# A change to a kernel

A Trainium2 kernel in Tile. Each change is traced through the code before it is run; then its result is given, and at the end why.

## The inputs

From the reference program:

~~~python
D_MODEL = 1024
BATCH = 1
SEQ = 1024
DEPTH = 1
PLE_DIM = 256
CONV_HEADS = 8
CONV_HEAD_DIM = 64
CONV_WIDTH = CONV_HEADS * CONV_HEAD_DIM
CONV_K = 3
MLA_HEADS = 8
Q_LORA = 256
KV_LORA = 128
QK_NOPE = 64
QK_ROPE = 32
V_HEAD = 64
MLA_WIDTH = MLA_HEADS * V_HEAD
D_MIX = CONV_WIDTH + MLA_WIDTH
D_IN = 3 * CONV_WIDTH + Q_LORA + KV_LORA + QK_ROPE
D_FF = 2816
FFN_CONV_K = 3
Q_BLOCK = 128
ROPE_THETA = 10000.0
EPS = 1e-6
kernel_name = "hybrid_shortconv_mla_convffn_ple"
_first_inputs = setup_inputs
_narrow_inputs = setup_inputs
~~~

The reference program's inputs, by name, type and shape:

~~~text
x: float32 [1, 1024, 1024]
p: float32 [1, 1, 1024, 256]
norm_mix_g: float32 [1, 1024]
w_in: float32 [1, 1024, 1952]
conv_w: float32 [1, 3, 512]
q_norm_g: float32 [1, 256]
w_uq: float32 [1, 256, 768]
kv_norm_g: float32 [1, 128]
w_ukv: float32 [1, 128, 1024]
w_o: float32 [1, 1024, 1024]
norm_ffn_g: float32 [1, 1024]
w_up: float32 [1, 1024, 5632]
ffn_conv_w: float32 [1, 3, 5632]
ffn_conv_b: float32 [1, 5632]
w_down: float32 [1, 2816, 1024]
ple_norm_g: float32 [1, 1024]
w_ple_gate: float32 [1, 1024, 1024]
w_ple_proj: float32 [1, 256, 1024]
final_norm_g: float32 [1024]
~~~

## The kernel

This version passes the check below. Parts that the changes do not touch are left out, as marked.

~~~python
from contextlib import ExitStack
import concourse.bass as bass
import concourse.tile as tile
from concourse import mybir
from concourse._compat import with_exitstack
F32 = mybir.dt.float32
FR = mybir.dt.float32r
I32 = mybir.dt.int32
AF = mybir.ActivationFunctionType
ALU = mybir.AluOpType
AX = mybir.AxisListType
P = 128
S = 1024
D = 1024
H = 8
NC_ = D // P
NFF = 22
EPS = 1e-6
SCALE = 96.0 ** -0.5
DGROUPS = [3, 3, 3, 2]
POOLW = 256
ACTN = (0, 3, 6)
V_MIX, V_FFN, V_PLE, V_FIN, V_Q, V_KV, V_CW, V_FW, V_FB = 0, 8, 16, 24, 32, 34, 35, 47, 179
NV = 223
U_CONV, U_OC, U_OM, U_UP, U_GATE, U_PROJ = 0, 12, 16, 20, 64, 72
@with_exitstack
def tile_block(ctx, tc, xT, pT, wlat, wun, wdn, wuq, wukv, vecs, cst, out):
    nc = tc.nc
    mm = nc.tensor.matmul
    act = nc.scalar.activation
    tt = nc.vector.tensor_tensor
    ptt = nc.gpsimd.tensor_tensor
    stt = nc.vector.scalar_tensor_tensor
    ctx.enter_context(tc.manual_schedule(engines={mybir.EngineType.PE}))
    def pool(name, side, bufs=1):
        st = ExitStack()
        p = st.enter_context(tc.tile_pool(name=name, bufs=bufs, side=side, reuse_waits="tile"))
        return p, st.close
    const, const_done = pool("const", "left")
    wp, wp_done = pool("wp", "left", 2)
    tmp, tmp_done = pool("tmp", "left", 4)
    pst = ExitStack()
    ps = pst.enter_context(tc.tile_pool(name="ps", bufs=2, space=bass.MemoryType.PSUM, reuse_waits="tile"))
    ps_done = pst.close
    dram = ctx.enter_context(tc.tile_pool(name="dram", bufs=1, space=bass.MemoryType.DRAM))
    f = lambda t: t.bitcast(F32)
    HALF = [slice(0, 512), slice(512, 1024)]
    tpool = [tmp]
    def ft(dt=F32, shape=None):
        return tpool[0].tile(shape or [P, S], dt, name="tmp")
    def big():
        return ps.tile([P, S], F32, name="big")
    smallf = [lambda: ps.tile([P, 512], F32, name="small", bufs=4)]
    def small():
        return smallf[0]()
    def halves(p):
        return [p[:, s] for s in HALF]
    def pieces(acc):
        if isinstance(acc, list):
            return [(acc[i], HALF[i]) for i in range(2)]
        return [(acc, slice(0, S))]
    clock = [0.0]
    later = []
    def defer(us, fn):
        later.append((clock[0] + us, len(later), fn))
    def tick(us):
        clock[0] += us
        while True:
            due = [x for x in later if x[0] <= clock[0]]
            if not due:
                return
            x = min(due)
            later.remove(x)
            x[2]()
    def flush():
        while later:
            x = min(later)
            later.remove(x)
            x[2]()
    vec = const.tile([P, NV], F32, name="vec")
    nc.scalar.dma_start(out=vec, in_=vecs)
    ident = const.tile([P, P], F32, name="ident")
    ones = const.tile([P, 1], F32, name="ones")
    nc.vector.memset(ones, 1.0)
    eps = const.tile([P, 1], F32, name="eps")
    nc.vector.memset(eps, EPS)
    warm = const.tile([P, 1], F32, name="warm")
    act(out=warm, in_=eps, func=AF.Copy)
    onesr = const.tile([P, P], FR, name="onesr")
    nc.vector.memset(f(onesr), 1.0)
    def vc(i):
        return vec[:, i:i + 1]
    def load_raw(src, n=1024, eng=None):
        raw = wp.tile([P, n], F32, name="wraw", bufs=3)
        (eng or nc.sync).dma_start(out=raw, in_=src)
        return raw
    def load_unit(src, n=1024):
        raw = load_raw(src, n)
        wh = wp.tile([P, n], FR, name="whi")
        wl = wp.tile([P, n], FR, name="wlo")
        act(out=wh, in_=raw, func=AF.Copy)
        ptt(out=wl, in0=raw, in1=f(wh), op=ALU.subtract)
        return wh, wl
    def gemm(acc, wh, wl, xh, xl, first, last, sl=HALF, more=False):
        hv = acc if isinstance(acc, list) else halves(acc)
        for p, s in zip(hv, sl):
            mm(p, wh, xh[:, s], start=first, stop=False, skip_group_check=more)
        for p, s in zip(hv, sl):
            mm(p, wh, xl[:, s], start=False, stop=False, skip_group_check=more)
        for p, s in zip(hv, sl):
            mm(p, wl, xh[:, s], start=False, stop=last, skip_group_check=more)
        tick(0.00127 * sum(x.stop - x.start for x in sl))
    def blocks(acc, w, base, xh, xl, ks, n):
        for k in ks:
            c = slice((base + k) * P, (base + k) * P + P)
            gemm(acc, w[0][:, c], w[1][:, c], xh[k], xl[k], k == 0, k == n - 1)
    def unit_gemm(u, xh, xl, acc=None):
        w = load_unit(wun[u])
        acc = acc or big()
        blocks(acc, w, 0, xh, xl, range(8), 8)
        return acc
    def rsqrt(y, v, t):
        ts = nc.vector.tensor_scalar
        yi = y.bitcast(I32)
        ts(out=yi, in0=v.bitcast(I32), scalar1=1, scalar2=None, op0=ALU.logical_shift_right)
        ts(out=yi, in0=yi, scalar1=-1.0, scalar2=float(0x5F3759DF), op0=ALU.mult, op1=ALU.add)
        for _ in range(3):
            act(out=t, in_=y, func=AF.Square)
            stt(out=t, in0=t, scalar=-0.5, in1=v, op0=ALU.mult, op1=ALU.mult)
            stt(out=y, in0=t, scalar=1.5, in1=y, op0=ALU.add, op1=ALU.mult)
    def rbc(ss, dim, r, wait, then, gap=0.5, sh=None, sl=None):
        n = ss.shape[1]
        sh = sh or ft(FR)[:, 0:n]
        sl = sl or ft(FR)[:, 0:n]
        nc.vector.tensor_copy(out=sh, in_=ss)
        tt(out=sl, in0=ss, in1=f(sh), op=ALU.subtract)
        q = ft()[:, 0:n]
        parts = [slice(c, min(c + 512, n)) for c in range(0, n, 512)]
        def part(i):
            s = parts[i]
            p = small()[:, 0:s.stop - s.start]
            mm(p, onesr, sh[:, s], start=True, stop=False)
            mm(p, onesr, sl[:, s], start=False, stop=True)
            act(out=ss[:, s], in_=p, func=AF.Identity, scale=1.0 / dim, bias=eps)
            rsqrt(r[:, s], ss[:, s], q[:, s])
            if i + 1 < len(parts):
                defer(gap, lambda: part(i + 1))
            else:
                then(r)
        defer(wait, lambda: part(0))
    def rbc_last(sums, dim, then):
        n = sums[0].shape[1] // P
        p8 = small()
        for t in range(n):
            for i, ss in enumerate(sums):
                mm(p8[:, t:t + 1], ss[:, t * P:t * P + P], ones, start=i == 0, stop=i == len(sums) - 1)
        v, y, t = [const.tile([P, n], F32, name=m) for m in ("rv", "ry", "rt")]
        nc.vector.tensor_scalar(out=v, in0=p8[:, 0:n], scalar1=1.0 / dim, scalar2=EPS, op0=ALU.mult, op1=ALU.add)
        act(out=t, in_=v, func=AF.Sqrt)
        nc.vector.reciprocal(out=y, in_=t)
        stt(out=t, in0=y, scalar=-0.5, in1=y, op0=ALU.mult, op1=ALU.mult)
        tt(out=t, in0=t, in1=v, op=ALU.mult)
        stt(out=y, in0=t, scalar=1.5, in1=y, op0=ALU.add, op1=ALU.mult)
        p = small()[:, 0:n * P]
        for t in range(n):
            mm(p[:, t * P:t * P + P], y[:, t:t + 1].to_broadcast([P, P]), ident, start=True, stop=True)
        then(p)
    def conv3(src, w, bias):
        t = ft()
        if bias is None:
            act(out=t, in_=src, func=AF.Copy, scale=vc(w + 1))
        else:
            act(out=t, in_=src, func=AF.Identity, scale=vc(w + 1), bias=vc(bias))
        stt(out=t[:, 1:S], in0=src[:, 0:S - 1], scalar=vc(w), in1=t[:, 1:S], op0=ALU.mult, op1=ALU.add)
        stt(out=t[:, 0:S - 1], in0=src[:, 1:S], scalar=vc(w + 2), in1=t[:, 0:S - 1], op0=ALU.mult, op1=ALU.add)
        return t
    def split(src, hi, lo, eng=None):
        nc.scalar.copy(out=hi, in_=src)
        (eng or nc.gpsimd).tensor_tensor(out=lo, in0=src, in1=f(hi), op=ALU.subtract)
    def split_gain(x, g, hi, lo):
        act(out=hi, in_=x, func=AF.Copy, scale=g)
        stt(out=lo, in0=x, scalar=g, in1=f(hi), op0=ALU.mult, op1=ALU.subtract)
    def square_acc(ss, x, first, eng=None):
        if first:
            act(out=ss, in_=x, func=AF.Square)
        else:
            q = ft()[:, 0:x.shape[1]]
            act(out=q, in_=x, func=AF.Square)
            (eng or nc.gpsimd).tensor_tensor(out=ss, in0=ss, in1=q, op=ALU.add)
    def times(out_, acc, b):
        for p, s in pieces(acc):
            tt(out=out_[:, s], in0=p, in1=b[:, s], op=ALU.mult)
    latp, lat_done = pool("latp", "left")
    hp, h_done = pool("hp", "right")
    rawp, raw_done = pool("rawp", "right")
    qh = [latp.tile([P, S], FR, name=f"qh{i}") for i in range(2)]
    ql = [latp.tile([P, S], FR, name=f"ql{i}") for i in range(2)]
    kvh = latp.tile([P, S], FR, name="kvh")
    kvl = latp.tile([P, S], FR, name="kvl")
    T = latp.tile([P, S], F32, name="ropet")
    kth = [latp.tile([P, S], FR, name=f"kth{i}") for i in range(3)]
    ktl = [latp.tile([P, S], FR, name=f"ktl{i}") for i in range(3)]
    hh = [hp.tile([P, S], FR, name=f"hh{c}") for c in range(NC_)]
    hl = [hp.tile([P, S], FR, name=f"hl{c}") for c in range(NC_)]
    ss = rawp.tile([P, S], F32, name="ss")
# ... lines 206 to 208 left out
    for c in range(NC_):
        raw = load_raw(wlat[c], 448)
# ... lines 211 to 218 left out
        wh = wp.tile([P, 512], FR, name="whi")
        wl = wp.tile([P, 384], FR, name="wlo")
# ... lines 221 to 229 left out
        tt(out=wl, in0=raw[:, 0:384], in1=f(wh)[:, 0:384], op=ALU.subtract)
        tt(out=wh[:, 384:448], in0=raw[:, 384:448], in1=f(wh)[:, 448:512], op=ALU.subtract)
# ... lines 232 to 242 left out
    rawq = [rawp.tile([P, S], F32, name=f"rawq{i}") for i in range(2)]
    rawkv = rawp.tile([P, S], F32, name="rawkv")
    rawkr = rawp.tile([P, S], F32, name="rawkr")
    nc.vector.tensor_copy(out=rawq[0], in_=pq[0])
    nc.scalar.copy(out=rawq[1], in_=pq[1])
# ... lines 248 to 250 left out
        nc.scalar.copy(out=rawkv[:, s], in_=pkv[h])
        nc.scalar.copy(out=krt[64:128, s], in_=pkr[h][0:64])
        tt(out=rawkr[64:128, s], in0=pkr[h][64:128], in1=krt[64:128, s], op=ALU.add)
    def lat_norm(rows, dim, g, his, los):
        for i, t in enumerate(rows):
            square_acc(ss, t, i == 0)
        def then(r):
            for i, t in enumerate(rows):
                stt(out=t, in0=t, scalar=vc(g + i), in1=r, op0=ALU.mult, op1=ALU.mult)
                split(t, his[i], los[i])
        r = rawp.tile([P, S], F32, name="rbc")
        defer(14.0, lambda: rbc(ss, dim, r, 6.0, then, sh=kth[1], sl=kth[2]))
    r1 = [None]
    def lat_q():
        for t in rawq:
            ptt(out=t, in0=t, in1=r1[0], op=ALU.mult)
        lat_norm(rawq, 256, V_Q, qh, ql)
    def lat_kv():
        ptt(out=rawkv, in0=rawkv, in1=r1[0], op=ALU.mult)
        lat_norm([rawkv], 128, V_KV, [kvh], [kvl])
    def k_split(b, r, c, src):
        act(out=kth[b][r, c], in_=src, func=AF.Copy, scale=SCALE)
        stt(out=ktl[b][r, c], in0=src, scalar=SCALE, in1=f(kth[b])[r, c], op0=ALU.mult, op1=ALU.subtract)
    def lat_kr():
        tt(out=rawkr[64:128], in0=rawkr[64:128], in1=r1[0][64:128], op=ALU.mult)
        tt(out=rawkr[64:128], in0=rawkr[64:128], in1=T[64:128], op=ALU.mult)
        sw = ft()
        nc.scalar.copy(out=sw[64:96], in_=rawkr[96:128])
        nc.scalar.copy(out=sw[96:128], in_=rawkr[64:96])
        tt(out=sw[64:128], in0=sw[64:128], in1=rawkr[64:128], op=ALU.add)
        k_split(0, slice(64, 128), slice(0, S), sw[64:128])
        for i in range(1, 3):
            nc.vector.tensor_copy(out=kth[i][64:128], in_=f(kth[0])[64:128])
            nc.vector.tensor_copy(out=ktl[i][64:128], in_=f(ktl[0])[64:128])
    def set_r1(r):
        r1[0] = r
        defer(10, lat_q)
        defer(42, lat_kv)
        defer(80, lat_kr)
    rbc(ss, D, hp.tile([P, S], F32, name="rbc"), 6.0, set_r1)
    ycp, yc_done = pool("ycp", "left")
    yh, yl = [], []
    for b in range(4):
        pc = unit_gemm(U_CONV + 3 * b, hh, hl)
        t0 = ft()
        times(t0, pc, r1[0])
        pg = unit_gemm(U_CONV + 3 * b + 1, hh, hl)
        ptt(out=t0, in0=t0, in1=r1[0], op=ALU.mult)
        tt(out=t0, in0=pg, in1=t0, op=ALU.mult)
        t1 = conv3(t0, V_CW + 3 * b, None)
        ptt(out=t1, in0=t1, in1=r1[0], op=ALU.mult)
        pb = unit_gemm(U_CONV + 3 * b + 2, hh, hl)
        tt(out=t1, in0=pb, in1=t1, op=ALU.mult)
        a = ycp.tile([P, S], FR, name=f"ych{b}")
        z = ycp.tile([P, S], FR, name=f"ycl{b}")
# ... lines 306 to 313 left out
    YH = [yp.tile([P, S], FR, name=f"ymh{i}") for i in range(4)]
    YL = [yp.tile([P, S], FR, name=f"yml{i}") for i in range(4)]
    V = [atp.tile([P, H, P], FR, name=f"v{k}") for k in range(8)]
    kwh = atp.tile([P, 512], FR, name="kwh")
    kwl = atp.tile([P, 512], FR, name="kwl")
    raw = load_raw(wukv)
    vwh = atp.tile([P, 512], FR, name="vwh")
    vwl = atp.tile([P, 512], FR, name="vwl")
    nc.scalar.copy(out=vwh, in_=raw[:, 512:1024])
    ptt(out=vwl, in0=raw[:, 512:1024], in1=f(vwh), op=ALU.subtract)
    nc.scalar.copy(out=kwh, in_=raw[:, 0:512])
    ptt(out=kwl, in0=raw[:, 0:512], in1=f(kwh), op=ALU.subtract)
    def v_chunk(k):
        c = slice(k * P, k * P + P)
        p = small()
        mm(p, kvh[:, c], vwh, start=True, stop=False)
        mm(p, kvh[:, c], vwl, start=False, stop=False)
        mm(p, kvl[:, c], vwh, start=False, stop=True)
        p3 = p.rearrange("p (h v) -> p h v", v=64)
        nc.scalar.copy(out=V[k][:, :, 0:64], in_=p3)
        tt(out=V[k][:, :, 64:128], in0=p3, in1=f(V[k])[:, :, 0:64], op=ALU.subtract)
        tick(0.65)
    def k_pair(h, n):
        p = small()
        c = slice(h * 64, h * 64 + P)
        gemm([p], kwh[:, c], kwl[:, c], kvh, kvl, True, True, [HALF[n]])
        for i in range(2):
            k_split((h + i) % 3, slice(0, 64), HALF[n], p[i * 64:i * 64 + 64])
    uq = [None]
    def q_head(h, n):
        if h % 2 == 0 and n == 0:
            uq[0] = load_unit(wuq[h // 2], 512)
        if n == 0:
            qT[h] = [atp.tile([P, S], FR, name=m, bufs=2) for m in ("qth", "qtl")]
        p = small()
        s = HALF[n]
        wh, wl = uq[0]
# ... lines 351 to 354 left out
        tt(out=q, in0=p, in1=T[:, s], op=ALU.mult)
        split(q, qT[h][0][:, s], qT[h][1][:, s])
    qT = {}
    x1d = dram.tile([NC_, P, S], F32, name="x1d")
    oc = {}
    ow = {}
    def out_conv(d, ks):
        if d % 2 == 0 and ks[0] == 0:
            ow[d // 2] = load_unit(wun[U_OC + d // 2])
        if d not in oc:
            oc[d] = [small(), small()] if d == 7 else big()
        blocks(oc[d], ow[d // 2], d % 2 * 4, yh, yl, ks, 4)
        if ks[-1] == 3:
            x = ft()
            nc.sync.dma_start(out=x, in_=xT[d])
            for p, s in pieces(oc[d]):
                tt(out=x[:, s], in0=p, in1=x[:, s], op=ALU.add)
            nc.sync.dma_start(out=x1d[d], in_=x)
    NT = 8 * H
    E_ = {}
    PT = {}
    def scores(i):
# ... lines 377 to 387 left out
        m = const.tile([P, 1], F32, name="mx", bufs=4)
        su = const.tile([P, 1], F32, name="sm", bufs=4)
# ... lines 390 to 392 left out
        nc.vector.reciprocal(out=su, in_=su)
# ... lines 394 to 402 left out
    def transposes(i):
        if i % 2 == 0:
            PT[i // 2] = (ptp.tile([P, 8, 256], FR, name="pth"), ptp.tile([P, 8, 256], FR, name="ptl"))
        pth, ptl = PT[i // 2]
# ... lines 407 to 416 left out
    def values(j):
        h = j // 4
        pth, ptl = PT.pop(j)
# ... lines 420 to 427 left out
        y = yp.tile([P, 256], F32, name="yt", bufs=3)
        nc.scalar.copy(out=y[b], in_=o[64:128])
        tt(out=y[b], in0=o[0:64], in1=y[b], op=ALU.add)
        nc.gpsimd.tensor_copy(out=YH[h // 2][b, c], in_=y[b])
        ptt(out=YL[h // 2][b, c], in0=y[b], in1=f(YH[h // 2])[b, c], op=ALU.subtract)
# ... lines 433 to 464 left out
    lat_done()
    xt, xt_done = pool("xt", "left", 9)
    sp, s_done = pool("sp", "left")
    plp, pl_done = pool("plp", "left")
    x1 = [xt.tile([P, S], F32, name="xt") for c in range(NC_)]
    for d in range(NC_):
        nc.sync.dma_start(out=x1[d], in_=x1d[d])
    x2d = dram.tile([NC_, P, S], F32, name="x2d")
    accs = {}
    ws = {}
    def out_mla(d, ks):
        if d % 2 == 0 and ks[0] == 0:
            ws[d // 2] = load_unit(wun[U_OM + d // 2])
        if d not in accs:
            accs[d] = [small(), small()] if d == 2 else big()
        blocks(accs[d], ws[d // 2], d % 2 * 4, YH, YL, ks, 4)
# ... lines 481 to 484 left out
    ss = ft()
    ph = []
    for d in range(NC_):
        out_mla(d, [3] if d < 3 else [0, 1, 2, 3])
        for p, s in pieces(accs[d]):
            tt(out=x1[d][:, s], in0=p, in1=x1[d][:, s], op=ALU.add)
        square_acc(ss, x1[d], d == 0)
        nc.sync.dma_start(out=x2d[d], in_=x1[d])
        if d in (3, 4):
            raw = load_raw(pT[d - 3])
            ph.append((plp.tile([P, S], FR, name=f"pth{d}"), plp.tile([P, S], FR, name=f"ptl{d}")))
            split(raw, *ph[-1])
    y_done()
    ps_done()
    pb = ctx.enter_context(tc.tile_pool(name="pb", bufs=8, space=bass.MemoryType.PSUM, reuse_waits="tile"))
    def bank():
        return pb.tile([P, 512], F32, name="bk")
    smallf[0] = bank
    T1S, T2S = HALF
    def moving(y1, y2, one, two):
        b = {}
        def put(name, src, mk, n):
            h, z = mk(), mk()
            nc.scalar.copy(out=h, in_=src)
            tt(out=z, in0=src, in1=f(h), op=ALU.subtract)
            if n == 1:
                b[name[0]] = (h, z)
            else:
                for m, s in zip(name, HALF):
                    b[m] = (h[:, s], z[:, s])
        put(["b11"], y1[:, T1S], one, 1)
        put(["b21", "b22"], y2, two, 2)
        sub = ALU.subtract
        tt(out=y1[:, T1S], in0=y1[:, T2S], in1=y1[:, T1S], op=sub)
        tt(out=y1[:, T2S], in0=y2[:, T2S], in1=y1[:, T2S], op=sub)
        put(["t1", "t3"], y1, two, 2)
        tt(out=y2[:, T2S], in0=y2[:, T2S], in1=y1[:, T1S], op=sub)
        tt(out=y2[:, T1S], in0=y2[:, T1S], in1=y2[:, T2S], op=sub)
        put(["t4", "t2"], y2, two, 2)
        return b
    def stationary(g, u, n, mid, mk):
        lo, hi = slice(0, n), slice(n, 2 * n)
        a = {}
        def put(names, src, h, z, eng):
            nc.scalar.copy(out=h, in_=src)
            eng.tensor_tensor(out=z, in0=src, in1=f(h), op=ALU.subtract)
            for i, m in enumerate(names):
                c = slice(i * n, i * n + n)
                a[m] = (h[:, c], z[:, c])
        w2 = lambda m: wp.tile([P, 2 * n], FR, name=m)
        put(["a11", "a12"], g, w2("whi"), w2("wlo"), nc.vector)
        s14, s23 = mk("s14"), mk("s23")
        tt(out=s14[:, lo], in0=u[:, lo], in1=u[:, hi], op=ALU.add)
        tt(out=s23[:, lo], in0=s14[:, lo], in1=g[:, lo], op=ALU.subtract)
        tt(out=s14[:, hi], in0=g[:, hi], in1=s23[:, lo], op=ALU.subtract)
        put(["s1", "s4"], s14, mid(2), mid(2), nc.vector)
        tt(out=s23[:, hi], in0=g[:, lo], in1=u[:, lo], op=ALU.subtract)
        put(["s2", "s3"], s23, mid(2), mid(2), nc.vector)
        put(["a22"], u[:, hi], mid(1), mid(1), nc.gpsimd)
        return a
    FULL = [slice(0, 512)]
    TERMS = {1: ("a11", "b11"), 2: ("a12", "b21"), 3: ("s4", "b22"), 4: ("a22", "t4"),
             5: ("s1", "t1"), 6: ("s2", "t2"), 7: ("s3", "t3")}
    BANK = {1: 0, 2: 0, 6: 1, 7: 1, 4: 1, 5: 2, 3: 2}
    FIRST = (1, 6, 5)
    class Unit:
        def __init__(self, a, bs, read):
            self.a, self.bs, self.read, self.banks = a, bs, read, {}
        def step(self, i):
            m = BANK[i]
            if i in FIRST:
                self.banks[m] = bank()
            p = self.banks[m]
            wh, wl = self.a[TERMS[i][0]]
            n = len(self.bs)
            for k, b in enumerate(self.bs):
                c = slice(k * P, k * P + P)
                xh, xl = b[TERMS[i][1]]
                gemm([p], wh[:, c], wl[:, c], xh, xl, i in FIRST and k == 0, k == n - 1, FULL, i not in FIRST)
            self.read(i, p)
    held = [None]
    def run(unit):
        for i in (1, 6, 5, 2, 7, 3):
            unit.step(i)
            if i == 1 and held[0]:
                held[0].step(4)
        held[0] = unit
    def run_last():
        held[0].step(4)
        held[0] = None
    bxp, bx_done = pool("bx", "right")
    pjd = dram.tile([NC_, P, S], F32, name="pjd")
    gud = dram.tile([NFF, P, S], F32, name="gud")
    hf = []
    b1 = lambda: bxp.tile([P, 512], FR, name="b1", bufs=24)
    b2 = lambda: bxp.tile([P, S], FR, name="b2", bufs=8)
    bt = lambda: xt.tile([P, S], FR, name="xt")
    def up_moving(r):
        sub = ALU.subtract
        bs = [{} for _ in range(4)]
        def put(src, h, z):
            nc.scalar.copy(out=h, in_=src)
            tt(out=z, in0=src, in1=f(h), op=sub)
            return h, z
        def norm(c):
            stt(out=x1[c], in0=x1[c], scalar=vc(V_FFN + c), in1=r, op0=ALU.mult, op1=ALU.mult)
        for k in range(4):
            norm(k)
            bs[k]["b11"] = put(x1[k][:, T1S], b1(), b1())
        for k in range(4):
            tt(out=x1[k][:, T1S], in0=x1[k][:, T2S], in1=x1[k][:, T1S], op=sub)
            bs[k]["t1"] = put(x1[k][:, T1S], b1(), b1())
        for k in range(4):
            norm(k + 4)
            h, z = put(x1[k + 4], b2(), b2())
            for m, s in zip(("b21", "b22"), HALF):
                bs[k][m] = (h[:, s], z[:, s])
        for k in range(4):
            tt(out=x1[k][:, T2S], in0=x1[k + 4][:, T2S], in1=x1[k][:, T2S], op=sub)
            bs[k]["t3"] = put(x1[k][:, T2S], b1(), b1())
        for k in range(4):
            y1, y2 = x1[k], x1[k + 4]
            tt(out=y2[:, T2S], in0=y2[:, T2S], in1=y1[:, T1S], op=sub)
            tt(out=y2[:, T1S], in0=y2[:, T1S], in1=y2[:, T2S], op=sub)
        for k in range(4):
            h, z = put(x1[k + 4], bt(), bt())
            for m, s in zip(("t4", "t2"), HALF):
                bs[k][m] = (h[:, s], z[:, s])
        hf.extend(bs)
    rbc(ss, D, plp.tile([P, S], F32, name="rbc"), 9.0, up_moving)
    for d in range(NC_):
        if d % 4 == 0:
            wj = load_unit(wun[U_PROJ + d // 4])
        acc = [bank(), bank()]
        for k in range(2):
            c = slice((d % 4 * 2 + k) * P, (d % 4 * 2 + k) * P + P)
            gemm(acc, wj[0][:, c], wj[1][:, c], ph[k][0], ph[k][1], k == 0, k == 1)
        t = ft()
        for p, s in pieces(acc):
            nc.scalar.copy(out=t[:, s], in_=p)
        nc.sync.dma_start(out=pjd[d], in_=t)
    pl_done()
    tmpb, tmpb_done = pool("tmpb", "left", 4)
    def up_unit(c):
        raws = [load_raw(wun[U_UP + 2 * c + j]) for j in range(2)]
        mid = lambda n: sp.tile([P, n * 512], FR, name=f"wm{n}", bufs=6 if n == 2 else 4)
        a = stationary(raws[0], raws[1], 512, mid, lambda m: sp.tile([P, S], F32, name=m))
        ag, au = tmp.tile([P, S], F32, name="tmp"), tmp.tile([P, S], F32, name="tmp")
        add = lambda o, p, q: tt(out=o, in0=p, in1=q, op=ALU.add)
        out_, half = [], []
        def read(i, p):
            g1, g2, u1, u2 = ag[:, T1S], ag[:, T2S], au[:, T1S], au[:, T2S]
            if i == 1:
                nc.scalar.copy(out=u1, in_=p)
            elif i == 5:
                add(u2, p, u1)
            elif i == 2:
                nc.scalar.copy(out=g1, in_=p)
            elif i == 7:
                add(u2, p, u2)
            elif i in (3, 6):
                add(g2, p, g2 if half else u1)
                half.append(i)
            else:
                add(u1, p, u1)
                tpool[0] = tmpb
                t = conv3(au, V_FW + 6 * c + 3, V_FB + 2 * c + 1)
                tt(out=t, in0=out_[0], in1=t, op=ALU.mult)
                nc.sync.dma_start(out=gud[c], in_=t)
            if i in (3, 6) and len(half) == 2:
                tpool[0] = tmpb
                t = conv3(ag, V_FW + 6 * c, V_FB + 2 * c)
                act(out=t, in_=t, func=AF.Silu)
                out_.append(t)
        return Unit(a, hf, read)
# ... lines 660 to 663 left out
    for c in range(2, NFF):
        run(up_unit(c))
    run_last()
    tmpb_done()
    s_done()
    xt_done()
    bx_done()
    tpool[0] = tmp
    xp, x_done = pool("xp", "left")
    x1 = [xp.tile([P, S], F32, name=f"x{c}") for c in range(NC_)]
    for d in range(NC_):
        nc.sync.dma_start(out=x1[d], in_=x2d[d])
    g1s = [xp.tile([P, 512], F32, name=f"g{j}") for j in range(4)]
    sp, s_done = pool("sq", "left")
    bxp, bx_done = pool("by", "right")
    e1 = lambda: bxp.tile([P, 512], FR, name="e1", bufs=8)
    e2 = lambda: bxp.tile([P, S], FR, name="e2", bufs=21)
    def group_moving(pairs):
        bs = []
        for q in pairs:
            y = [tmp.tile([P, S], F32, name="tmp") for _ in range(2)]
            for j in range(2):
                nc.sync.dma_start(out=y[j], in_=gud[2 * q + j])
            bs.append(moving(y[0], y[1], e1, e2))
        return bs
    def down_unit(col, pairs, bs, j, gi):
        n = len(pairs) * P
        raws = []
        for i in range(2):
            raws.append(load_raw(wdn[:, col + 2 * n * i:col + 2 * n * i + 2 * n], 2 * n))
        mid = lambda m: sp.tile([P, m * n], FR, name=f"wm{m}", bufs=6 if m == 2 else 4)
        a = stationary(raws[0], raws[1], n, mid, lambda m: sp.tile([P, 2 * n], F32, name=m))
        xa, xb = x1[2 * j], x1[2 * j + 1]
        def add(o, p):
            tt(out=o, in0=p, in1=o, op=ALU.add)
        def read(i, p):
            if i == 1:
                if gi == 0:
                    nc.scalar.copy(out=g1s[j], in_=p)
                else:
                    add(g1s[j], p)
            else:
                add({2: xa[:, T1S], 6: xa[:, T2S], 5: xb[:, T2S], 7: xb[:, T2S], 3: xa[:, T2S], 4: xb[:, T1S]}[i], p)
            if gi == len(DGROUPS) - 1:
                if i == 1:
                    for o in (xa[:, T2S], xb[:, T1S], xb[:, T2S]):
                        tt(out=o, in0=o, in1=g1s[j], op=ALU.add)
                if i == 4:
                    for d in (2 * j, 2 * j + 1):
                        hh.append(e2())
                        hl.append(e2())
                        split_gain(x1[d], vc(V_PLE + d), hh[d], hl[d])
                        square_acc(ss, x1[d], d == 0)
        return Unit(a, bs, read)
    hh, hl = [], []
    ss = xp.tile([P, S], F32, name="ss")
    col = 0
    q0 = 0
    for gi, n in enumerate(DGROUPS):
        bs = group_moving(range(q0, q0 + n))
        for j in range(4):
            run(down_unit(col, range(q0, q0 + n), bs, j, gi))
            col += 4 * n * P
        q0 += n
    run_last()
    s_done()
    tl, tl_done = pool("tl", "left")
    tmpb, tmpb_done = pool("tmpb", "left", 3)
    r3 = [None]
    gate_pend = []
    last_sq = []
    PARTS = [(0, 512), (512, 768), (768, 1024)]
    sf = [tl.tile([P, b - a], F32, name=f"sf{i}") for i, (a, b) in enumerate(PARTS)]
    pjs = {}
    def gate_evac(i, d, pg, pj):
        a, b = PARTS[i]
        s = slice(a, b)
        g = ft()[:, 0:b - a]
        tt(out=g, in0=pg, in1=r3[0][:, s], op=ALU.mult)
        act(out=g, in_=g, func=AF.Sigmoid)
        if b == S and d == NC_ - 1:
            act(out=warm, in_=g[:, 0:1], func=AF.Sqrt)
        z = ft()[:, 0:b - a]
        tt(out=z, in0=pj, in1=g, op=ALU.mult)
        tt(out=x1[d][:, s], in0=x1[d][:, s], in1=z, op=ALU.add)
        if b == S and d == NC_ - 1:
            tt(out=z, in0=x1[d][:, s], in1=x1[d][:, s], op=ALU.mult)
            last_sq.append(z)
        else:
            square_acc(sf[i], x1[d][:, s], d == 0, nc.vector)
        if b == S and d in (0, 1, 4):
            act(out=x1[d][:, s], in_=x1[d][:, s], func=AF.Copy, scale=vc(V_FIN + d))
    def set_r3(r):
        r3[0] = r
        while gate_pend:
            gate_evac(*gate_pend.pop(0))
    def final(i):
        a, b = PARTS[i]
        def put(d, o, r):
            stt(out=o, in0=x1[d][:, a:b], scalar=vc(V_FIN + d), in1=r, op0=ALU.mult, op1=ALU.mult)
        def put_late(d, r):
            o = x1[d][:, a:b]
            put(d, o, r)
            nc.sync.dma_start(out=out[d][:, a:b], in_=o)
        def run(r):
            if b < S:
                for d in range(NC_):
                    defer(9.0 + 2.0 * d, lambda d=d: put_late(d, r))
                return
            tpool[0] = tmpb
            rs = ft()[:, 0:b - a]
            nc.scalar.copy(out=rs, in_=r)
            for i, (d0, d1) in enumerate(((2, 3), (0, 5), (1, 6), (4, 7))):
                tpool[0] = tmp if i < 3 else tmpb
                o = ft(F32, [P, 2, b - a])
                for j, d in enumerate((d0, d1)):
                    if d in (0, 1, 4):
                        ptt(out=o[:, j], in0=x1[d][:, a:b], in1=rs, op=ALU.mult)
                    else:
                        put(d, o[:, j], r)
                eng = nc.scalar if i % 2 else nc.sync
                eng.dma_start(out=out[d0:d1 + 1:d1 - d0, :, a:b].rearrange("d p t -> p d t"), in_=o)
        return run
    rbc(ss, D, tl.tile([P, S], F32, name="rbc"), 8.0, set_r3)
    for i, (a, b) in enumerate(PARTS):
        s = slice(a, b)
        for d in range(NC_):
            w = load_unit(wun[U_GATE + d])
            pj = tl.tile([P, 512], F32, name="pj", bufs=4)[:, 0:b - a]
            nc.sync.dma_start(out=pj, in_=pjd[d][:, s])
            pg = bank()[:, 0:b - a]
            for k in range(NC_):
                c = slice(k * P, k * P + P)
                gemm([pg], w[0][:, c], w[1][:, c], hh[k], hl[k], k == 0, k == NC_ - 1, [s])
            if r3[0] is None:
                gate_pend.append((i, d, pg, pj))
            else:
                gate_evac(i, d, pg, pj)
        if b < S:
            rbc(sf[i], D, tl.tile([P, b - a], F32, name="rf"), 5.0, final(i))
        else:
            rbc_last([sf[i]] + last_sq, D, final(i))
    flush()
    tmpb_done()
    tl_done()
    bx_done()
# ... lines 810 to 815 left out
    dim = 32
# ... lines 817 to 828 left out
def kernel(**inputs):
# ... lines 830 to 834 left out
    def chunks(w):
        return w.reshape(-1, P, w.shape[1])
    def unit(w):
        return np.ascontiguousarray(chunks(w).transpose(1, 0, 2)).reshape(P, -1)
    def units_dk(w, per):
        k, n = w.shape[0] // P, w.shape[1] // P
        t = w.reshape(k, P, n // per, per, P).transpose(2, 1, 3, 0, 4)
        return [t[i].reshape(P, -1) for i in range(n // per)]
    w_in, w_o, w_up, w_dn = a["w_in"][0], a["w_o"][0], a["w_up"][0], a["w_down"][0]
# ... lines 844 to 849 left out
    for c in range(NFF):
        for o in (0, NFF * P):
            us.append(unit(w_up[:, o + c * P:o + c * P + P]))
    dn = []
    q0 = 0
    for n in DGROUPS:
        w = w_dn[2 * q0 * P:2 * (q0 + n) * P].reshape(n, 2, P, 4, 2, P)
        for j in range(4):
            dn.append(np.ascontiguousarray(w[:, :, :, j].transpose(2, 3, 1, 0, 4)).reshape(P, -1))
        q0 += n
    for d in range(NC_):
        us.append(unit(a["w_ple_gate"][0][:, d * P:d * P + P]))
    us += units_dk(a["w_ple_proj"][0], 4)
    def swap(w):
        return cat([w[..., 16:32], w[..., 0:16]], -1)
# ... lines 865 to 869 left out
    ukv = a["w_ukv"][0].reshape(P, H, 2, 64).transpose(0, 2, 1, 3).reshape(P, 1024)
    def col(v):
        return v.reshape(-1, P).T
    def convw(w):
        n = w.shape[1] // P
        return w.reshape(3, n, P).transpose(2, 1, 0)
# ... lines 876 to 893 left out
    for k, v in arrs.items():
# ... lines 895 to 897 left out
        args.append(nc.dram_tensor(f"in_{k}_dram", v.shape, F32, kind="ExternalInput").ap())
    args.append(nc.dram_tensor("out_0_dram", (NC_, P, S), F32, kind="ExternalOutput").ap())
# ... lines 900 to 905 left out
~~~

## The check

Each version is built for the chip and then run in the instruction-level simulator with its race detector on. The run must end, and the outputs must be finite and agree with the reference within bounds. A version can fail by a data race, a semaphore race, a deadlock, NaN or inf, wrong values, a read of memory that it has not written, or a refusal by the build. The simulator fills memory that was never written with NaN and refuses most reads of bytes that still belong to an earlier tile. Tile gives a tile its slot at its first write; tiles of one tag take their slots in the order in which the code first writes them, while other ready work may be reordered; a deadlock over slots is found when the kernel is built. The race detector takes semaphore waits and drains, with what follows from them, as order. Queue order serves between TensorE's matmuls and transposes, except in the row-tile case below; on another engine it does not order a compute instruction's write after an earlier compute instruction's read, whatever the distance. It also counts as data races, when nothing orders them, two engines on one PSUM bank and 32-partition quadrant, reads included; two matmuls from different row tiles of one tiling mode into one bank and quadrant; and two Pool instructions in which different Q7 cores both read or both write the same 16 partitions, the cores being counted from each operand's start partition. A wait on an engine's compute instruction covers its earlier compute instructions. Most reads of SBUF or PSUM bytes last written under another tensor's name are refused, padding included.

## Change 1, to the kernel above

~~~diff
--- before.py
+++ after.py
@@ -17,7 +17,7 @@
 NFF = 22
 EPS = 1e-6
 SCALE = 96.0 ** -0.5
-DGROUPS = [3, 3, 3, 2]
+GROUPS = [4, 3, 3, 3, 3, 3, 3]
 POOLW = 256
 ACTN = (0, 3, 6)
 V_MIX, V_FFN, V_PLE, V_FIN, V_Q, V_KV, V_CW, V_FW, V_FB = 0, 8, 16, 24, 32, 34, 35, 47, 179
@@ -86,20 +86,18 @@
     nc.vector.memset(eps, EPS)
     warm = const.tile([P, 1], F32, name="warm")
     act(out=warm, in_=eps, func=AF.Copy)
-    onesr = const.tile([P, P], FR, name="onesr")
-    nc.vector.memset(f(onesr), 1.0)
     def vc(i):
         return vec[:, i:i + 1]
     def load_raw(src, n=1024, eng=None):
         raw = wp.tile([P, n], F32, name="wraw", bufs=3)
         (eng or nc.sync).dma_start(out=raw, in_=src)
         return raw
-    def load_unit(src, n=1024):
+    loeng = [nc.gpsimd]
+    def load_unit(src, n=1024, to=None):
         raw = load_raw(src, n)
-        wh = wp.tile([P, n], FR, name="whi")
-        wl = wp.tile([P, n], FR, name="wlo")
+        wh, wl = to or (wp.tile([P, n], FR, name="whi"), wp.tile([P, n], FR, name="wlo"))
         act(out=wh, in_=raw, func=AF.Copy)
-        ptt(out=wl, in0=raw, in1=f(wh), op=ALU.subtract)
+        loeng[0].tensor_tensor(out=wl, in0=raw, in1=f(wh), op=ALU.subtract)
         return wh, wl
     def gemm(acc, wh, wl, xh, xl, first, last, sl=HALF, more=False):
         hv = acc if isinstance(acc, list) else halves(acc)
@@ -119,52 +117,42 @@
         acc = acc or big()
         blocks(acc, w, 0, xh, xl, range(8), 8)
         return acc
-    def rsqrt(y, v, t):
-        ts = nc.vector.tensor_scalar
-        yi = y.bitcast(I32)
-        ts(out=yi, in0=v.bitcast(I32), scalar1=1, scalar2=None, op0=ALU.logical_shift_right)
-        ts(out=yi, in0=yi, scalar1=-1.0, scalar2=float(0x5F3759DF), op0=ALU.mult, op1=ALU.add)
-        for _ in range(3):
-            act(out=t, in_=y, func=AF.Square)
-            stt(out=t, in0=t, scalar=-0.5, in1=v, op0=ALU.mult, op1=ALU.mult)
-            stt(out=y, in0=t, scalar=1.5, in1=y, op0=ALU.add, op1=ALU.mult)
-    def rbc(ss, dim, r, wait, then, gap=0.5, sh=None, sl=None):
-        n = ss.shape[1]
-        sh = sh or ft(FR)[:, 0:n]
-        sl = sl or ft(FR)[:, 0:n]
-        nc.vector.tensor_copy(out=sh, in_=ss)
-        tt(out=sl, in0=ss, in1=f(sh), op=ALU.subtract)
-        q = ft()[:, 0:n]
-        parts = [slice(c, min(c + 512, n)) for c in range(0, n, 512)]
-        def part(i):
-            s = parts[i]
-            p = small()[:, 0:s.stop - s.start]
-            mm(p, onesr, sh[:, s], start=True, stop=False)
-            mm(p, onesr, sl[:, s], start=False, stop=True)
-            act(out=ss[:, s], in_=p, func=AF.Identity, scale=1.0 / dim, bias=eps)
-            rsqrt(r[:, s], ss[:, s], q[:, s])
-            if i + 1 < len(parts):
-                defer(gap, lambda: part(i + 1))
-            else:
-                then(r)
-        defer(wait, lambda: part(0))
-    def rbc_last(sums, dim, then):
+    def norm(sums, dim, wait, then, gap=3.0):
         n = sums[0].shape[1] // P
-        p8 = small()
-        for t in range(n):
-            for i, ss in enumerate(sums):
-                mm(p8[:, t:t + 1], ss[:, t * P:t * P + P], ones, start=i == 0, stop=i == len(sums) - 1)
-        v, y, t = [const.tile([P, n], F32, name=m) for m in ("rv", "ry", "rt")]
-        nc.vector.tensor_scalar(out=v, in0=p8[:, 0:n], scalar1=1.0 / dim, scalar2=EPS, op0=ALU.mult, op1=ALU.add)
-        act(out=t, in_=v, func=AF.Sqrt)
-        nc.vector.reciprocal(out=y, in_=t)
-        stt(out=t, in0=y, scalar=-0.5, in1=y, op0=ALU.mult, op1=ALU.mult)
-        tt(out=t, in0=t, in1=v, op=ALU.mult)
-        stt(out=y, in0=t, scalar=1.5, in1=y, op0=ALU.add, op1=ALU.mult)
-        p = small()[:, 0:n * P]
-        for t in range(n):
-            mm(p[:, t * P:t * P + P], y[:, t:t + 1].to_broadcast([P, P]), ident, start=True, stop=True)
-        then(p)
+        ts, vt = nc.vector.tensor_scalar, nc.vector.tensor_tensor
+        def first():
+            p8 = small()
+            for t in range(n):
+                for i, ss in enumerate(sums):
+                    mm(p8[:, t:t + 1], ss[:, t * P:t * P + P], ones, start=i == 0, stop=i == len(sums) - 1)
+            v, y, t = [const.tile([P, 8], F32, name=m, bufs=2)[:, 0:n] for m in ("rv", "ry", "rt")]
+            ts(out=v, in0=p8[:, 0:n], scalar1=1.0 / dim, scalar2=EPS, op0=ALU.mult, op1=ALU.add)
+            yi = y.bitcast(I32)
+            ts(out=yi, in0=v.bitcast(I32), scalar1=1, scalar2=None, op0=ALU.logical_shift_right)
+            ts(out=yi, in0=yi, scalar1=-1.0, scalar2=float(0x5F3759DF), op0=ALU.mult, op1=ALU.add)
+            for _ in range(3):
+                vt(out=t, in0=y, in1=y, op=ALU.mult)
+                stt(out=t, in0=t, scalar=-0.5, in1=v, op0=ALU.mult, op1=ALU.mult)
+                stt(out=y, in0=t, scalar=1.5, in1=y, op0=ALU.add, op1=ALU.mult)
+            defer(gap, lambda: second(y))
+        def second(y):
+            rs = []
+            for t in range(n):
+                if t % 4 == 0:
+                    rs.append(small()[:, 0:min(4, n - t) * P])
+                c = t % 4 * P
+                mm(rs[-1][:, c:c + P], y[:, t:t + 1].to_broadcast([P, P]), ident, start=True, stop=True)
+            then(rs)
+        if wait is None:
+            first()
+        else:
+            defer(wait, first)
+    def spread(r, then):
+        def put(rs):
+            for p, s in zip(rs, HALF):
+                nc.scalar.copy(out=r[:, s], in_=p)
+            then(r)
+        return put
     def conv3(src, w, bias):
         t = ft()
         if bias is None:
@@ -259,7 +247,7 @@
                 stt(out=t, in0=t, scalar=vc(g + i), in1=r, op0=ALU.mult, op1=ALU.mult)
                 split(t, his[i], los[i])
         r = rawp.tile([P, S], F32, name="rbc")
-        defer(14.0, lambda: rbc(ss, dim, r, 6.0, then, sh=kth[1], sl=kth[2]))
+        defer(14.0, lambda: norm([ss], dim, 6.0, spread(r, then)))
     r1 = [None]
     def lat_q():
         for t in rawq:
@@ -287,7 +275,7 @@
         defer(10, lat_q)
         defer(42, lat_kv)
         defer(80, lat_kr)
-    rbc(ss, D, hp.tile([P, S], F32, name="rbc"), 6.0, set_r1)
+    norm([ss], D, 6.0, spread(hp.tile([P, S], F32, name="rbc"), set_r1))
     ycp, yc_done = pool("ycp", "left")
     yh, yl = [], []
     for b in range(4):
@@ -465,7 +453,7 @@
     lat_done()
     xt, xt_done = pool("xt", "left", 9)
     sp, s_done = pool("sp", "left")
-    plp, pl_done = pool("plp", "left")
+    tmpb, tmpb_done = pool("tmpb", "left", 4)
     x1 = [xt.tile([P, S], F32, name="xt") for c in range(NC_)]
     for d in range(NC_):
         nc.sync.dma_start(out=x1[d], in_=x1d[d])
@@ -488,11 +476,15 @@
         out_mla(d, [3] if d < 3 else [0, 1, 2, 3])
         for p, s in pieces(accs[d]):
             tt(out=x1[d][:, s], in0=p, in1=x1[d][:, s], op=ALU.add)
-        square_acc(ss, x1[d], d == 0)
+        if d < 7:
+            square_acc(ss, x1[d], d == 0)
+        else:
+            sq = ft()
+            act(out=sq, in_=x1[d], func=AF.Square)
         nc.sync.dma_start(out=x2d[d], in_=x1[d])
         if d in (3, 4):
             raw = load_raw(pT[d - 3])
-            ph.append((plp.tile([P, S], FR, name=f"pth{d}"), plp.tile([P, S], FR, name=f"ptl{d}")))
+            ph.append((tmpb.tile([P, S], FR, name="tmp"), tmpb.tile([P, S], FR, name="tmp")))
             split(raw, *ph[-1])
     y_done()
     ps_done()
@@ -501,27 +493,6 @@
         return pb.tile([P, 512], F32, name="bk")
     smallf[0] = bank
     T1S, T2S = HALF
-    def moving(y1, y2, one, two):
-        b = {}
-        def put(name, src, mk, n):
-            h, z = mk(), mk()
-            nc.scalar.copy(out=h, in_=src)
-            tt(out=z, in0=src, in1=f(h), op=ALU.subtract)
-            if n == 1:
-                b[name[0]] = (h, z)
-            else:
-                for m, s in zip(name, HALF):
-                    b[m] = (h[:, s], z[:, s])
-        put(["b11"], y1[:, T1S], one, 1)
-        put(["b21", "b22"], y2, two, 2)
-        sub = ALU.subtract
-        tt(out=y1[:, T1S], in0=y1[:, T2S], in1=y1[:, T1S], op=sub)
-        tt(out=y1[:, T2S], in0=y2[:, T2S], in1=y1[:, T2S], op=sub)
-        put(["t1", "t3"], y1, two, 2)
-        tt(out=y2[:, T2S], in0=y2[:, T2S], in1=y1[:, T1S], op=sub)
-        tt(out=y2[:, T1S], in0=y2[:, T1S], in1=y2[:, T2S], op=sub)
-        put(["t4", "t2"], y2, two, 2)
-        return b
     def stationary(g, u, n, mid, mk):
         lo, hi = slice(0, n), slice(n, 2 * n)
         a = {}
@@ -579,30 +550,32 @@
     b1 = lambda: bxp.tile([P, 512], FR, name="b1", bufs=24)
     b2 = lambda: bxp.tile([P, S], FR, name="b2", bufs=8)
     bt = lambda: xt.tile([P, S], FR, name="xt")
-    def up_moving(r):
+    def up_moving(rs):
         sub = ALU.subtract
         bs = [{} for _ in range(4)]
         def put(src, h, z):
             nc.scalar.copy(out=h, in_=src)
             tt(out=z, in0=src, in1=f(h), op=sub)
             return h, z
-        def norm(c):
-            stt(out=x1[c], in0=x1[c], scalar=vc(V_FFN + c), in1=r, op0=ALU.mult, op1=ALU.mult)
+        def scaled(c, i):
+            o = x1[c][:, HALF[i]]
+            stt(out=o, in0=o, scalar=vc(V_FFN + c), in1=rs[i], op0=ALU.mult, op1=ALU.mult)
         for k in range(4):
-            norm(k)
+            scaled(k, 0)
             bs[k]["b11"] = put(x1[k][:, T1S], b1(), b1())
         for k in range(4):
+            scaled(k, 1)
             tt(out=x1[k][:, T1S], in0=x1[k][:, T2S], in1=x1[k][:, T1S], op=sub)
             bs[k]["t1"] = put(x1[k][:, T1S], b1(), b1())
         for k in range(4):
-            norm(k + 4)
+            scaled(k + 4, 0)
+            scaled(k + 4, 1)
             h, z = put(x1[k + 4], b2(), b2())
             for m, s in zip(("b21", "b22"), HALF):
                 bs[k][m] = (h[:, s], z[:, s])
         for k in range(4):
             tt(out=x1[k][:, T2S], in0=x1[k + 4][:, T2S], in1=x1[k][:, T2S], op=sub)
             bs[k]["t3"] = put(x1[k][:, T2S], b1(), b1())
-        for k in range(4):
             y1, y2 = x1[k], x1[k + 4]
             tt(out=y2[:, T2S], in0=y2[:, T2S], in1=y1[:, T1S], op=sub)
             tt(out=y2[:, T1S], in0=y2[:, T1S], in1=y2[:, T2S], op=sub)
@@ -611,20 +584,25 @@
             for m, s in zip(("t4", "t2"), HALF):
                 bs[k][m] = (h[:, s], z[:, s])
         hf.extend(bs)
-    rbc(ss, D, plp.tile([P, S], F32, name="rbc"), 9.0, up_moving)
-    for d in range(NC_):
-        if d % 4 == 0:
-            wj = load_unit(wun[U_PROJ + d // 4])
+    wj = []
+    def embed(d):
+        if d == 0:
+            wj.append(load_unit(wun[U_PROJ]))
+        elif d > 3:
+            j = d % 4 * 256
+            wj.append(load_unit(wun[U_PROJ + 1][:, j:j + 256], 256, [sp.tile([P, 256], FR, name=m) for m in ("wjh", "wjl")]))
         acc = [bank(), bank()]
+        w = wj[-1]
         for k in range(2):
-            c = slice((d % 4 * 2 + k) * P, (d % 4 * 2 + k) * P + P)
-            gemm(acc, wj[0][:, c], wj[1][:, c], ph[k][0], ph[k][1], k == 0, k == 1)
+            c = slice((d % 4 * 2 * (d < 4) + k) * P, (d % 4 * 2 * (d < 4) + k) * P + P)
+            gemm(acc, w[0][:, c], w[1][:, c], ph[k][0], ph[k][1], k == 0, k == 1)
         t = ft()
         for p, s in pieces(acc):
             nc.scalar.copy(out=t[:, s], in_=p)
         nc.sync.dma_start(out=pjd[d], in_=t)
-    pl_done()
-    tmpb, tmpb_done = pool("tmpb", "left", 4)
+    norm([ss, sq], D, 5.0, up_moving)
+    for d in range(5):
+        embed(d)
     def up_unit(c):
         raws = [load_raw(wun[U_UP + 2 * c + j]) for j in range(2)]
         mid = lambda n: sp.tile([P, n * 512], FR, name=f"wm{n}", bufs=6 if n == 2 else 4)
@@ -661,6 +639,8 @@
     for i in (1, 5, 2, 3, 6, 7, 4):
         for unit in pair:
             unit.step(i)
+        for d in {1: [5], 5: [6], 2: [7]}.get(i, []):
+            embed(d)
     for c in range(2, NFF):
         run(up_unit(c))
     run_last()
@@ -669,66 +649,56 @@
     xt_done()
     bx_done()
     tpool[0] = tmp
+    loeng[0] = nc.vector
     xp, x_done = pool("xp", "left")
     x1 = [xp.tile([P, S], F32, name=f"x{c}") for c in range(NC_)]
-    for d in range(NC_):
-        nc.sync.dma_start(out=x1[d], in_=x2d[d])
-    g1s = [xp.tile([P, 512], F32, name=f"g{j}") for j in range(4)]
-    sp, s_done = pool("sq", "left")
-    bxp, bx_done = pool("by", "right")
-    e1 = lambda: bxp.tile([P, 512], FR, name="e1", bufs=8)
-    e2 = lambda: bxp.tile([P, S], FR, name="e2", bufs=21)
-    def group_moving(pairs):
-        bs = []
-        for q in pairs:
-            y = [tmp.tile([P, S], F32, name="tmp") for _ in range(2)]
-            for j in range(2):
-                nc.sync.dma_start(out=y[j], in_=gud[2 * q + j])
-            bs.append(moving(y[0], y[1], e1, e2))
-        return bs
-    def down_unit(col, pairs, bs, j, gi):
-        n = len(pairs) * P
-        raws = []
-        for i in range(2):
-            raws.append(load_raw(wdn[:, col + 2 * n * i:col + 2 * n * i + 2 * n], 2 * n))
-        mid = lambda m: sp.tile([P, m * n], FR, name=f"wm{m}", bufs=6 if m == 2 else 4)
-        a = stationary(raws[0], raws[1], n, mid, lambda m: sp.tile([P, 2 * n], F32, name=m))
-        xa, xb = x1[2 * j], x1[2 * j + 1]
-        def add(o, p):
-            tt(out=o, in0=p, in1=o, op=ALU.add)
-        def read(i, p):
-            if i == 1:
-                if gi == 0:
-                    nc.scalar.copy(out=g1s[j], in_=p)
+    gp, g_done = pool("gp", "right", 12)
+    gt = lambda: gp.tile([P, S], FR, name="gu")
+    hh, hl, wg = [], [], []
+    def gate_unit():
+        d = len(wg)
+        wg.append(load_unit(wun[U_GATE + d], to=(gt(), gt()) if d < 6 else None))
+    col = 0
+    c0 = 0
+    for g, n in enumerate(GROUPS):
+        last = g == len(GROUPS) - 1
+        gu = []
+        for k in range(n):
+            y = ft()
+            nc.sync.dma_start(out=y, in_=gud[c0 + k])
+            gu.append((gt(), gt()))
+            split(y, *gu[-1], nc.vector)
+        if g == 0:
+            for d in range(NC_):
+                nc.sync.dma_start(out=x1[d], in_=x2d[d])
+        gh, gl = [x[0] for x in gu], [x[1] for x in gu]
+        for d in range(NC_):
+            if d % 2 == 0:
+                w = load_unit(wdn[:, col:col + 2 * n * P], 2 * n * P)
+                col += 2 * n * P
+            if d == 0:
+                p01 = [[bank(), bank()] for _ in range(2)]
+                for i in range(2):
+                    blocks(p01[i], w, i * n, gh, gl, range(2), n)
+            p = p01[d] if d < 2 else [bank(), bank()]
+            blocks(p, w, d % 2 * n, gh, gl, range(2 if d < 2 else 0, n), n)
+            for q, s in pieces(p):
+                tt(out=x1[d][:, s], in0=q, in1=x1[d][:, s], op=ALU.add)
+            if last:
+                if d == 0:
+                    ss = xp.tile([P, S], F32, name="ss")
+                    sq = xp.tile([P, S], F32, name="sq")
+                hh.append(xp.tile([P, S], FR, name=f"hh{d}"))
+                hl.append(xp.tile([P, S], FR, name=f"hl{d}"))
+                split_gain(x1[d], vc(V_PLE + d), hh[d], hl[d])
+                if d < 7:
+                    square_acc(ss, x1[d], d == 0, nc.vector)
                 else:
-                    add(g1s[j], p)
-            else:
-                add({2: xa[:, T1S], 6: xa[:, T2S], 5: xb[:, T2S], 7: xb[:, T2S], 3: xa[:, T2S], 4: xb[:, T1S]}[i], p)
-            if gi == len(DGROUPS) - 1:
-                if i == 1:
-                    for o in (xa[:, T2S], xb[:, T1S], xb[:, T2S]):
-                        tt(out=o, in0=o, in1=g1s[j], op=ALU.add)
-                if i == 4:
-                    for d in (2 * j, 2 * j + 1):
-                        hh.append(e2())
-                        hl.append(e2())
-                        split_gain(x1[d], vc(V_PLE + d), hh[d], hl[d])
-                        square_acc(ss, x1[d], d == 0)
-        return Unit(a, bs, read)
-    hh, hl = [], []
-    ss = xp.tile([P, S], F32, name="ss")
-    col = 0
-    q0 = 0
-    for gi, n in enumerate(DGROUPS):
-        bs = group_moving(range(q0, q0 + n))
-        for j in range(4):
-            run(down_unit(col, range(q0, q0 + n), bs, j, gi))
-            col += 4 * n * P
-        q0 += n
-    run_last()
-    s_done()
+                    act(out=sq, in_=x1[d], func=AF.Square)
+                if d in (1, 3, 5):
+                    gate_unit()
+        c0 += n
     tl, tl_done = pool("tl", "left")
-    tmpb, tmpb_done = pool("tmpb", "left", 3)
     r3 = [None]
     gate_pend = []
     last_sq = []
@@ -738,19 +708,20 @@
     def gate_evac(i, d, pg, pj):
         a, b = PARTS[i]
         s = slice(a, b)
-        g = ft()[:, 0:b - a]
+        gz = ft()
+        g, z = gz[:, 0:b - a], gz[:, 512:512 + b - a]
         tt(out=g, in0=pg, in1=r3[0][:, s], op=ALU.mult)
         act(out=g, in_=g, func=AF.Sigmoid)
-        if b == S and d == NC_ - 1:
-            act(out=warm, in_=g[:, 0:1], func=AF.Sqrt)
-        z = ft()[:, 0:b - a]
         tt(out=z, in0=pj, in1=g, op=ALU.mult)
         tt(out=x1[d][:, s], in0=x1[d][:, s], in1=z, op=ALU.add)
         if b == S and d == NC_ - 1:
             tt(out=z, in0=x1[d][:, s], in1=x1[d][:, s], op=ALU.mult)
             last_sq.append(z)
+        elif d == 0:
+            act(out=sf[i], in_=x1[d][:, s], func=AF.Square)
         else:
-            square_acc(sf[i], x1[d][:, s], d == 0, nc.vector)
+            act(out=g, in_=x1[d][:, s], func=AF.Square)
+            tt(out=sf[i], in0=sf[i], in1=g, op=ALU.add)
         if b == S and d in (0, 1, 4):
             act(out=x1[d][:, s], in_=x1[d][:, s], func=AF.Copy, scale=vc(V_FIN + d))
     def set_r3(r):
@@ -765,16 +736,15 @@
             o = x1[d][:, a:b]
             put(d, o, r)
             nc.sync.dma_start(out=out[d][:, a:b], in_=o)
-        def run(r):
+        def run(rs):
+            r = rs[0]
             if b < S:
                 for d in range(NC_):
                     defer(9.0 + 2.0 * d, lambda d=d: put_late(d, r))
                 return
-            tpool[0] = tmpb
-            rs = ft()[:, 0:b - a]
+            rs = tl.tile([P, b - a], F32, name="rf")
             nc.scalar.copy(out=rs, in_=r)
             for i, (d0, d1) in enumerate(((2, 3), (0, 5), (1, 6), (4, 7))):
-                tpool[0] = tmp if i < 3 else tmpb
                 o = ft(F32, [P, 2, b - a])
                 for j, d in enumerate((d0, d1)):
                     if d in (0, 1, 4):
@@ -784,11 +754,13 @@
                 eng = nc.scalar if i % 2 else nc.sync
                 eng.dma_start(out=out[d0:d1 + 1:d1 - d0, :, a:b].rearrange("d p t -> p d t"), in_=o)
         return run
-    rbc(ss, D, tl.tile([P, S], F32, name="rbc"), 8.0, set_r3)
+    norm([ss, sq], D, 6.0, spread(xp.tile([P, S], F32, name="rbc"), set_r3))
     for i, (a, b) in enumerate(PARTS):
         s = slice(a, b)
         for d in range(NC_):
-            w = load_unit(wun[U_GATE + d])
+            if d == len(wg):
+                gate_unit()
+            w = wg[d]
             pj = tl.tile([P, 512], F32, name="pj", bufs=4)[:, 0:b - a]
             nc.sync.dma_start(out=pj, in_=pjd[d][:, s])
             pg = bank()[:, 0:b - a]
@@ -800,13 +772,12 @@
             else:
                 gate_evac(i, d, pg, pj)
         if b < S:
-            rbc(sf[i], D, tl.tile([P, b - a], F32, name="rf"), 5.0, final(i))
+            norm([sf[i]], D, 4.0, final(i))
         else:
-            rbc_last([sf[i]] + last_sq, D, final(i))
+            norm([sf[i]] + last_sq, D, None, final(i), gap=0.0)
     flush()
-    tmpb_done()
     tl_done()
-    bx_done()
+    g_done()
     x_done()
     tmp_done()
     wp_done()
@@ -851,12 +822,10 @@
         for o in (0, NFF * P):
             us.append(unit(w_up[:, o + c * P:o + c * P + P]))
     dn = []
-    q0 = 0
-    for n in DGROUPS:
-        w = w_dn[2 * q0 * P:2 * (q0 + n) * P].reshape(n, 2, P, 4, 2, P)
-        for j in range(4):
-            dn.append(np.ascontiguousarray(w[:, :, :, j].transpose(2, 3, 1, 0, 4)).reshape(P, -1))
-        q0 += n
+    c0 = 0
+    for n in GROUPS:
+        dn += units_dk(w_dn[c0 * P:(c0 + n) * P], 2)
+        c0 += n
     for d in range(NC_):
         us.append(unit(a["w_ple_gate"][0][:, d * P:d * P + P]))
     us += units_dk(a["w_ple_proj"][0], 4)
~~~

### Trace

1. The diff, in order.
- `GROUPS` replaces `DGROUPS`.
- `onesr` goes, and `load_unit` gains `to` and `loeng`.
- `rsqrt`, `rbc` and `rbc_last` become `norm` and `spread`, with tags `rv`, `ry`, `rt` at bufs 2 and PSUM tiles from `small()`.
- The latent and first norms use them.
- `plp` becomes an earlier `tmpb`, and `sq` holds the last square.
- `moving` goes. `up_moving` takes PSUM halves.
- `embed(0..4)` runs up front and `embed(5..7)` inside the pair loop, with `wjh`, `wjl` in `sp`.
- The down projection becomes direct, using pool `gp` (12 slots, tag `gu`). `wg` keeps the gate weights.
- `gate_evac` packs two halves of one `tmp` tile. `final` reads PSUM. Host packing of `dn` changes.

2. `norm.first`. For n=8 it writes `p8[:, t:t+1]`, one column per t, each group closed before the next starts. With two sums, the start is on `ss` and the stop on `sq`. Does a later start damage an earlier column? The Trainium skill's PSUM page says `first_mm` clears the bank's bits and not its data, and column t is complete before t+1 starts. The columns stand. `ones` is memset at the top.

3. `norm.second`. `y[:, t:t+1].to_broadcast([P, P])` times `ident` puts y[n] in every output row. t=0..3 fill one bank, t=4..7 a second, and `spread` zips two banks with `HALF`. For sizes 512 and 256 the list has one entry, and `run` takes `rs[0]`. `ident` is now read about 9 us on the clock after the first `norm` is called. Its write is in left-out lines, so its order cannot be confirmed here.

4. `ss` in `lat_norm`. The old code copied it into `kth[1]` and `kth[2]` at 14; now it is read at 14+6. Does `lat_kv` overwrite it first? Relative to `set_r1`, `lat_q` runs at 10, its sums are read at 30, and `second` comes at 33. `lat_kv` squares into `ss` at 42, finishing near 65, and `lat_kr` is at 80. The four conv blocks tick 12·8·1.3 = 125 us, so the work fits. `kth[1]` and `kth[2]` lose a scratch write; rows 64:128 come from `lat_kr` and rows 0:64 from `k_split`, exactly as `kth[0]` always did.

5. `up_moving`. `stt(out=o, in0=o, ..., in1=rs[i])` has one PSUM input, which is legal on VectorE. For k<4, half 0 is scaled, then b11 is taken; half 1 is scaled before the subtraction that reads it. Both halves of k+4 are scaled before b21/b22. The merged loop touches, of the `x1` tiles, only `x1[k]` and `x1[k+4]` in each trip, so values are unchanged. It runs at 5+3=8 us; `embed(0..4)` ticks 5·2.6=13 us, so `hf` is filled before the pair steps.

6. `embed` indices. The projection unit's columns are (d%4·2+k)·128. For d>3 the slice `j = d % 4 * 256` is loaded alone and the base falls to 0. `wjh` has one slot, so `embed(5)`'s load waits for `embed(4)`'s matmuls, earlier on PE. No cycle.

7. `tmp` slots (4) in the pair loop. First writes run: au0, au1 (step 1), t5, t6, then ag0, ag1 (step 2), then t7. When t7 is to be written, au0, au1, ag0 and ag1 hold all four. Does this lock? t7 only keeps its two banks uncopied. PE goes on with steps 3 and 6: live banks are the pair's bank 2 tiles (2), t7's acc (2) and the new bank 1 tiles (2), six of eight. At step 6 `conv3(ag...)` reads ag0 and writes a `tmpb` tile, after which ag0 frees and t7 gets its slot. The ACT part of that conv is independent ready work and may go ahead of t7's copy. The next `tmp` tile in order belongs to unit 2, later. The wait resolves.

8. `tmpb` slots (4). `ph` holds all four until `embed(7)`'s matmuls. The first other writer is `conv3` at i=6, while `embed(7)` stands after i=2 on PE. Freed in time. `wraw` has three slots and pair unit 1's raws are read without needing `wm2` slots except through `s14`/`s23`, so `embed(5)`'s raw is not blocked by them. The pair needs eight `wm2` of six: the `s14` splits end at step 3, before unit 1 needs its s2/s3 at step 6.

9. Space, up phase, in bytes. `wp` 28672, `tmp` 16384, `xt` 36864, `sp` 40960+2048, `tmpb` 16384, `bx` 24·2048+8·4096=81920: total 223232 plus `const`. The old code with `plp` open had 28672+16384+36864+40960+20480+81920=225280 plus a `const` larger by `onesr`. The new peak is lower than one that builds.

10. Space, down phase. `xp` has x 8, ss, sq, hh/hl 16, rbc: 27·4096=110592. `gp` 49152, `wp` 28672, `tmp` 16384, `tl` 2048+1024+1024+8192+1024=13312. The sum is 218112, below the same old peak.

11. Down loops. The groups sum to 4+18=22. `units_dk(..., 2)` gives columns (d%2·n+k)·128, matching `blocks(p, w, d % 2 * n, ...)`, and a unit is 2nP wide, matching the `col` step. First trip, n=4: `p01` does k=0,1 for d=0 and 1, then k=2,3; start is only at k=0, stop at k=3, and each accumulator has its own bank. For d=1, `w` is still the d=0 load. n=3 leaves k=2 for the second call. Last group: columns end at 8·22·128=22528. `gud[c0+k]` pairs with rows (c0+k)·P.

12. `gu` slots. Group 0 takes 8, group 1 takes 4 free plus 2 released after group 0's d=7. In the last group 6 of 12 are held; gates 0..2 take the previous group's 6. Gates 3..5 come in the first part, after the last group's matmuls on PE, and take its 6. Gates 6 and 7 take the two `whi`/`wlo` slots, and no `load_unit` follows that wants them.

13. Gate phase. `set_r3` falls at 9 us, inside d=1 (5.2 us each), so only d=0 is pending. `gz[:, 512:1024]` fits for width 512. The last `z` stays in its `tmp` tile until `first()`, run immediately by `wait is None`.

14. `final` for b<S keeps `r` in a bank for up to 23 us while new `pg` tiles of 2.6 us each come. Can PE wait for a release that never comes? `put_late` needs only `r` and `x1[d]`, both produced already, so the release does not depend on a later matmul. VectorE reads one PSUM operand. In the last part the Pool products use the SBUF copy `rs = tl.tile(...)`, so Pool never touches PSUM. `flush` takes the zero-gap `second` first, then late writes; the four `o` tiles take the four `tmp` slots, which the `gz` tiles leave.

15. Weighing. No fault was found. The riskiest new accesses are t7 in the full `tmp` pool, closed by `conv3(ag, ...)` at step 6 with six banks live, and the early read of `ident`, whose writer is out of sight. The forecast is that the version ends with finite, matching values.

Verdict before the run: it passes the check (chance of passing: 85 in 100).

### Result

The version passed the check. It also gave the right result on a Trainium2 chip.

## Why change 1 passed

A near version deadlocked:

~~~text
DeadlockException: Deadlock detected!
Tile wm2_5162 (needed by I-5164, InstTensorCopy from kernel.py::500) is waiting for a slot of tag 'wm2' (without tag= or offset=, a tile's tag is its name) of pool 'sp' (bufs=6); all of that tag's slots are held by wm2_5129, wm2_5130, wm2_5134, wm2_5135, wm2_5157, wm2_5158.
Tile whi_5148 (needed by I-5150, InstTensorCopy from kernel.py::500) is waiting for a slot of tag 'whi' (without tag= or offset=, a tile's tag is its name) of pool 'wp' (bufs=2); all of that tag's slots are held by whi_5094, whi_5120.
[cut]
~~~

From that version to this one:

~~~diff
--- before.py
+++ after.py
@@ -587,10 +587,13 @@
     wj = []
     def embed(d):
-        if d % 4 == 0:
-            wj.append(load_unit(wun[U_PROJ + d // 4]))
+        if d == 0:
+            wj.append(load_unit(wun[U_PROJ]))
+        elif d > 3:
+            j = d % 4 * 256
+            wj.append(load_unit(wun[U_PROJ + 1][:, j:j + 256], 256, [sp.tile([P, 256], FR, name=m) for m in ("wjh", "wjl")]))
         acc = [bank(), bank()]
         w = wj[-1]
         for k in range(2):
-            c = slice((d % 4 * 2 + k) * P, (d % 4 * 2 + k) * P + P)
+            c = slice((d % 4 * 2 * (d < 4) + k) * P, (d % 4 * 2 * (d < 4) + k) * P + P)
             gemm(acc, w[0][:, c], w[1][:, c], ph[k][0], ph[k][1], k == 0, k == 1)
         t = ft()
@@ -637,5 +640,5 @@
         for unit in pair:
             unit.step(i)
-        for d in {1: [5], 5: [6, 7]}.get(i, []):
+        for d in {1: [5], 5: [6], 2: [7]}.get(i, []):
             embed(d)
     for c in range(2, NFF):
~~~

The tightest place is tag `whi` of `wp`, with two slots. PE is under `manual_schedule`, so its instructions keep the written order.

In the near version `embed(4)` loaded the second projection unit into `whi`/`wlo`, and embeds 5 to 7 read it inside the pair loop. The message says `whi_5148` waits while `whi_5094` and `whi_5120` hold both slots. Likely these are the second pair unit's a11/a12, the projection unit and the first pair unit's a11/a12. `whi_5094` is freed only after `embed(7)`, which stands on PE behind the second unit's step 1. That step needs `whi_5148`: a cycle. The full `wm2` tag likely follows from it, since its slots are freed by later pair steps.

Here `elif d > 3:` loads 256 columns at a time into `wjh`/`wjl` of `sp`. Only the first projection unit stays in `whi`. Its last reader is `embed(3)`, ahead of the pair on PE, so both pair units find a slot. The one `wjh` slot that embeds 5 to 7 each need is freed by the matmuls of the preceding embed.

The deciding rule, from the message and the code, is that a slot's release may not stand on PE behind an instruction that needs the slot. Moving `embed(7)` after step 2 does not break that cycle by itself; that move alone is not run.

The trace in hindsight. Steps 6 to 8 came nearest. Step 6 clears the single `wjh` slot, step 7 the four `tmp` slots and six banks, and step 8 `tmpb`, `wraw` and `wm2`. None counts `whi` in the pair phase: one projection unit plus two pair units for two slots, safe because `embed(3)` precedes the pair. That was the closest risk; step 12 counts `whi` only for the gates. Step 9 is slightly off where it calls the old `const` larger by `onesr`: the change also grows `rv`, `ry` and `rt` from one [P, 2] tile each to two [P, 8] tiles each, 168 bytes more before padding against the 512 of `onesr`, so the gap is smaller but its conclusion holds. The sums 223232 and 218112 recount, as do the 22528 columns. Steps 7 and 8 lean on the left-out lines that build `pair`, and step 3 on the unseen write of `ident`. The pass settles the doubts about `ident` and t7.

To carry over. When work is interleaved into a phase with a fixed PE order, count every tag its operands hold, and check that each slot's last reader stands on PE before the first instruction that needs the slot's next tile.
